# A change to a kernel

A Trainium2 kernel in raw Bass. Each change is traced through the code before it is run; then its result is given, and at the end why.

## The inputs

From the reference program:

~~~python
D_MODEL = 1024
BATCH = 1
SEQ = 512
DEPTH = 2
GRID_W = 64
CTX_LEN = 256
N_EVEN = (DEPTH + 1) // 2
N_ODD = DEPTH // 2
FOURIER_GROUPS = 4
FOURIER_DIM = 128
FOURIER_WIDTH = FOURIER_GROUPS * FOURIER_DIM
NA_HEADS = 8
NA_HEAD_DIM = 64
NA_WIDTH = NA_HEADS * NA_HEAD_DIM
NA_KH_MAX = 8
NA_KW = 16
AB_IN = FOURIER_WIDTH + 3 * NA_WIDTH
AB_OUT = FOURIER_WIDTH + NA_WIDTH
DIFF_HEADS = 8
DIFF_HEAD_DIM = 64
DIFF_V_DIM = 2 * DIFF_HEAD_DIM
DIFF_QK_WIDTH = DIFF_HEADS * 2 * DIFF_HEAD_DIM
DIFF_V_WIDTH = DIFF_HEADS * DIFF_V_DIM
ROPE_THETA = 10000.0
Q_BLOCK = 128
MLP_HIDDEN = 4 * D_MODEL
NORM_EPS = 1e-6
SUBLN_EPS = 1e-5
NEG_INF = -1e30
kernel_name = 'hybrid_fourier_natten_diffattn_dit'
_drawn_inputs = setup_inputs
def setup_inputs(seed: int = 0) -> dict:
    key = jax.random.key(seed)
    ks = jax.random.split(key, 22)
    D = D_MODEL
    def nrm(k, shape, scale):
        return jax.random.normal(k, shape, jnp.float32) * scale
    return {
        'x': nrm(ks[0], (BATCH, SEQ, D), 1.0),
        'c': nrm(ks[1], (BATCH, D), 1.0),
        'ctx': nrm(ks[2], (BATCH, CTX_LEN, D), 1.0),
        'c_ctx': nrm(ks[3], (D,), 1.0),
        'w_mod': nrm(ks[4], (DEPTH, D, 6 * D), 0.5 * D ** -0.5),
        'b_mod': nrm(ks[5], (DEPTH, 6 * D), 0.02),
        'norm_mix_g': 1.0 + nrm(ks[6], (DEPTH, D), 0.02),
        'norm_mlp_g': 1.0 + nrm(ks[7], (DEPTH, D), 0.02),
        'w_mlp_in': nrm(ks[8], (DEPTH, D, MLP_HIDDEN), D ** -0.5),
        'w_mlp_out': nrm(ks[9], (DEPTH, MLP_HIDDEN, D), MLP_HIDDEN ** -0.5),
        'w_in_ab': nrm(ks[10], (N_EVEN, D, AB_IN), D ** -0.5),
        'w_out_ab': nrm(ks[11], (N_EVEN, AB_OUT, D), AB_OUT ** -0.5),
        'na_rpb': nrm(ks[12], (N_EVEN, NA_HEADS, 2 * NA_KH_MAX - 1, 2 * NA_KW - 1), 0.1),
        'w_qkv_diff': nrm(ks[13], (N_ODD, D, 2 * DIFF_QK_WIDTH + DIFF_V_WIDTH), D ** -0.5),
        'w_out_diff': nrm(ks[14], (N_ODD, DIFF_V_WIDTH, D), DIFF_V_WIDTH ** -0.5),
        'diff_lq1': nrm(ks[15], (N_ODD, DIFF_HEAD_DIM), 0.1),
        'diff_lk1': nrm(ks[16], (N_ODD, DIFF_HEAD_DIM), 0.1),
        'diff_lq2': nrm(ks[17], (N_ODD, DIFF_HEAD_DIM), 0.1),
        'diff_lk2': nrm(ks[18], (N_ODD, DIFF_HEAD_DIM), 0.1),
        'diff_subln_g': 1.0 + nrm(ks[19], (N_ODD, DIFF_V_DIM), 0.02),
        'final_norm_g': 1.0 + nrm(ks[20], (D,), 0.02),
    }
def setup_inputs(seed=0):
    import zlib
    import numpy as np
    out = dict(_drawn_inputs(seed))
    spreads = {}
    factors = {'norm_mix_g': 8.0,
     'norm_mlp_g': 4.524,
     'na_rpb': 8.0,
     'diff_lq1': 6.785,
     'diff_lk1': 8.0,
     'diff_lq2': 7.208,
     'diff_lk2': 200.0,
     'diff_subln_g': 200.0,
     'final_norm_g': 25.963}
    for name, (base, spread) in spreads.items():
        noise = np.random.default_rng([zlib.crc32(name.encode()), seed]).standard_normal(out[name].shape)
        drawn = base * np.exp(spread * noise) if base else spread * noise
        out[name] = jnp.asarray(drawn.astype(out[name].dtype))
    for name, factor in factors.items():
        out[name] = (out[name] * factor).astype(out[name].dtype)
    return out
~~~

## The kernel

This version passes the check below. Parts that the changes do not touch are left out, as marked.

~~~python
from contextlib import ExitStack, contextmanager
import numpy as np
import concourse.bass as bass
from concourse import mybir
F32 = mybir.dt.float32
F32R = mybir.dt.float32r
ALU = mybir.AluOpType
ACT = mybir.ActivationFunctionType
AX = mybir.AxisListType
P = 128
D = 1024
KT = D // P
# ... lines 13 to 80 left out
def build(nc, t):
    ctx = ExitStack()
    with ctx:
# ... lines 84 to 152 left out
        t2h, t2l, t2f = (at(n, [P, 4, TOK // 2], dt, t2_at + o) for n, dt, o in
                         (("t2h", F32R, 0), ("t2l", F32R, half), ("t2f", F32, half)))
        t3h, t3l, t3f = (at(n, [P, 4, TOK // 2], dt, t3_at + o) for n, dt, o in
                         (("t3h", F32R, 0), ("t3l", F32R, half), ("t3f", F32, half)))
        t4h, t4l, t4f = (at(n, [P, 4, TOK // 2], dt, t4_at + o) for n, dt, o in
                         (("t4h", F32R, 0), ("t4l", F32R, half), ("t4f", F32, half)))
        t1f = at("t1f", [P, 4, TOK // 2], F32, scr + size(4, TOK))
# ... lines 160 to 262 left out
        tf_made = sem("tf_made")
        t_hi = sem("t_hi")
        t_lo = sem("t_lo")
# ... lines 266 to 293 left out
        dsteps = sem("dsteps")
# ... lines 295 to 398 left out
        EVEN = TOK // 2
# ... lines 400 to 441 left out
        H0, H1 = slice(0, EVEN), slice(EVEN, TOK)
        def quarter(b, q):
            i, tok = ((0, H1), (1, H1), (0, H0), (1, H0))[q]
# ... lines 445 to 456 left out
        def _(sp):
# ... lines 458 to 465 left out
            for dst, name in ((ident, "ident"), (lam_in, "lam"), (b_mod, "b_mod"), (gains, "gains"), (mask, "mask"),
                              (subg, "subln")):
                sp.dma_start(dst[:], t[name]).then_inc(consts_in, 16)
# ... lines 469 to 556 left out
                        load_unit(r + j)
                load_mod(cs[-1] + 1, range(4))
            for c in (8, 9):
                for k in range(4 if c == 8 else 0, 8, 2):
                    if c == 8 or k < 4:
                        load_unit(M0 + LAST_R + 4 + (k - 4 if c == 8 else 4 + k) // 2)
                    load_mod(c, (k, k + 1))
            for r in range(LAST_R + 8, LAST_R + 12):
                load_unit(M0 + r)
            sp.wait_ge(norm_rows, 6)
            sp.wait_ge(mod_done, PE_MODS + 10)
            sp.dma_start(cosb[:], t["cos"]).then_inc(table_in, 16)
            sp.dma_start(sinb[:], t["sin"]).then_inc(table_in, 16)
            for u in range(FIRST["k1"], FIRST["out1"]):
                load_unit(raw_of(u) + SLOTS)
            sp.wait_ge(kl1, 2)
            sp.dma_start(oneh[:], t["oneh"]).then_inc(oneh_in, 16)
            for u in range(FIRST["out1"], FIRST["mlp1"]):
                load_unit(raw_of(u) + SLOTS)
            sp.wait_ge(unit_done, FIRST["out1"] + 1)
            load_mod(10, range(4))
            for i in range(16):
                load_unit(raw_of(FIRST["mlp1"] + i) + SLOTS)
                if i in MOD_LATE:
                    load_mod(*MOD_LATE[i])
            with sp.Fori(1, HID_BLOCKS - 1) as b:
                for i in range(16):
                    load_unit_b(raw_of(FIRST["mlp1"] + i) + SLOTS, b)
            for i in range(16 - SLOTS):
                load_unit(raw_of(FIRST["mlp1"] + i) + SLOTS + 48)
            for k in range(KT):
                sp.wait_ge(out_made, k + 1)
                sp.dma_start(t["out"][:, k, 0:256], out_t[:, k, 0:256]).then_inc(out_stored, 16)
            for n, k in enumerate((0, 1, 5, 2, 3, 6, 4, 7)):
                if k < 5:
                    sp.wait_ge(out_made, KT + k + 1)
                else:
                    sp.wait_ge(out_pool, k - 4)
                sp.dma_start(t["out"][:, k, 256:LAT], out_t[:, k, 256:LAT]).then_inc(out_stored, 16)
            sp.wait_ge(out_stored, 32 * KT)
        @block.gpsimd
        def _(pool):
            def low(u, pieces=1, b=None):
                pool.wait_ge(hi_made, u + 1 if b is None else u + 1 + 16 * b)
                r, s = raw_of(u), u % SLOTS
                src = w_sum if r is None else raw[:, r % SLOTS]
                for p in range(pieces):
                    sl = slice(p * (1024 // pieces), (p + 1) * (1024 // pieces))
                    ins = nc.gpsimd.tensor_tensor(w_lo[:, s, sl], src[:, sl], w_hi[:, s, sl].bitcast(F32),
                                                  op=ALU.subtract)
                ins.then_inc(lo_made, 1)
            def lows(first, last, split=0):
                for u in range(first + AHEAD, last + AHEAD):
                    low(u, 4)
            def norm(i, nxt):
                if i:
                    low(nxt + AHEAD, 4)
                tok = part(i, 1)[3]
                for k in range(KT):
                    if i == 0 and k == 4:
                        low(nxt + AHEAD, 4)
                    if k == 0 or i == 0 and k == 4:
                        pool.wait_ge(h_made, step(i, 1, k))
                    pool.wait_ge(hh_made, step(i, 1, k) + 1)
                    nc.gpsimd.tensor_tensor(h_lo[:, k, tok], tmp_b[:, k % 2, tok], h_hi[:, k, tok].bitcast(F32),
                                            op=ALU.subtract).then_inc(h_made, 1)
            def first_mlp():
                def summed(dst, a, b, op):
                    for p in range(4):
                        sl = slice(256 * p, 256 * p + 256)
                        ins = nc.gpsimd.tensor_tensor(dst[:, sl], a[:, sl], b[:, sl], op=op)
                    ins.then_inc(w_sums, 1)
                for w in range(4, 8):
                    low(M0 + w, 4)
                for b in range(1, BLOCKS):
                    w, r, n = M0 + block_first(b), M0 + block_raw(b), 4 * (b - 1)
                    a11, a21, a12, a22 = (raw[:, (r + j) % SLOTS] for j in range(4))
                    def raw_here(j):
                        pool.wait_ge(raw_in[(r + j) % SLOTS], 16 * ((r + j) // SLOTS + 1))
                    def outer_sums():
# ... lines 637 to 643 stand in the diff
                        raw_here(0)
                        pool.wait_ge(w_sums, n + 1)
                        summed(a21, a11, a21, ALU.subtract)
                    if b < 7:
                        outer_sums()
                    low(w, 4)
                    pool.wait_ge(w_sums, n + 2)
                    pool.wait_ge(lo_made, w + 1)
                    summed(a11, w_sum, a11, ALU.subtract)
                    low(w + 1, 4)
                    raw_here(2)
                    pool.wait_ge(w_sums, n + 3)
                    pool.wait_ge(lo_made, w + 2)
                    summed(w_sum, a12, a11, ALU.subtract)
                    for j in range(2, 11 if b < 6 else 7):
                        low(w + j, 4)
                for w in range(8):
                    low(M0 + LAST_W + w, 4)
                for u in range(AHEAD):
                    low(M1 + u, 4)
            def mlp():
                u0 = FIRST["mlp1"] + AHEAD + 1
                with pool.Fori(0, HID_BLOCKS - 1) as b:
                    for i in range(16):
                        low(u0 + i, 4, b)
                for i in range(15 - AHEAD):
                    low(u0 + 48 + i, 4)
            for u in range(AHEAD):
                low(u, 4)
            norm(0, FIRST["f"])
            lows(FIRST["f"] + 1, FIRST["out0"] - 2)
            def bias_masked(hp):
                pool.wait_ge(bias_in[hp % 2], 32 * (hp // 2 + 1))
                for i in range(2):
                    bv = bias[:, hp % 2, i].rearrange("p v (c r) -> p v c r", r=ROWS)
                    for v in range(3):
                        ins = nc.gpsimd.tensor_tensor(bv[:, v], mask[:, v].unsqueeze(2).broadcast_to([P, 32, ROWS]),
                                                      bv[:, v], op=ALU.subtract)
                ins.then_inc(bias_ok, 1)
                pool.wait_ge(bias_ok, hp + 1)
            def bias_low(hp, v):
                for i in range(2):
                    pool.wait_ge(bh_made, 6 * hp + 2 * v + i + 1)
                    nc.gpsimd.tensor_tensor(bias_lo[:, hp % 2, i, v], bias[:, hp % 2, i, v], bias_hi[i][v][:].bitcast(F32),
                                            op=ALU.subtract).then_inc(bl_made, 1)
            def heads_low(hp):
                if hp == 1:
                    pool.wait_ge(unit_done, FIRST["out0"])
                pool.wait_ge(qh_made, hp + 1)
                nc.gpsimd.tensor_tensor(q_lo[hp][:], q0[:, hp], q_hi[hp][:].bitcast(F32), op=ALU.subtract).then_inc(ql_made, 1)
                pool.wait_ge(kh_made, hp + 1)
                nc.gpsimd.tensor_tensor(k_lo[hp][:], k0[:, hp], k_hi[hp][:].bitcast(F32), op=ALU.subtract).then_inc(kl_made, 1)
            def out_low(j):
                hp, sl = j // 3, slice(256 * (j % 3), 256 * (j % 3) + 256)
                pool.wait_ge(oh_made, j + 1)
                nc.gpsimd.tensor_tensor(o0_lo[:, hp, sl], o0_raw[j % 2][:], o0_hi[:, hp, sl].bitcast(F32),
                                        op=ALU.subtract).then_inc(ol_made, 1)
            heads_low(0)
            bias_masked(0)
            lows(FIRST["out0"] - 2, FIRST["out0"] - 1)
            for v in range(3):
                bias_low(0, v)
            lows(FIRST["out0"] - 1, FIRST["out0"])
            for hp in range(HPAIRS):
                more = hp + 1 < HPAIRS
                if more:
                    bias_masked(hp + 1)
                if hp:
                    out_low(3 * hp - 3)
                if more:
                    bias_low(hp + 1, 0)
                if hp:
                    out_low(3 * hp - 2)
                if more:
                    heads_low(hp + 1)
                    bias_low(hp + 1, 1)
                if hp:
                    out_low(3 * hp - 1)
                if more:
                    bias_low(hp + 1, 2)
# ... lines 724 to 779 left out
        def _(act):
# ... lines 781 to 798 left out
            def first_mlp():
                def turn_high(j, dst, src):
                    act.wait_ge(tf_made, (2, 3, 2, 4)[j])
                    nc.scalar.activation(dst, src, ACT.Copy).then_inc(t_hi, 1)
# ... lines 803 to 818 left out
                turn_high(0, h_hi[:, 0:4, H1], t1f[:])
                turn_high(1, t2h[:], t2f[:])
                turn_high(2, t3h[:], t3f[:])
                turn_high(3, t4h[:], t4f[:])
# ... lines 823 to 1010 left out
            for name, dst, scale in (("q0", q0, -1.0 / 8), ("k0", k0, 1.0)):
                for i in range(4):
# ... lines 1013 to 1015 left out
                    for bank, c0, n in even:
                        ins = nc.scalar.activation(dst[:, i, c0:c0 + n], ps[:, 2 * (u % 2) + bank, 0:n],
# ... lines 1018 to 1200 left out
        def _(dve):
            st = Steps(dve, dsteps)
            V = nc.vector
            tt = V.tensor_tensor
            def mod_step(c, k):
# ... lines 1206 to 1208 left out
                for v in range(vs):
                    if k == 0:
                        ins = V.tensor_scalar(mod_acc[:, v], w, cact[:, 0, v:v + 1], None, ALU.mult)
                    else:
                        dve.wait_ge(dsteps, st.n + 1 - vs)
                        ins = V.scalar_tensor_tensor(out=mod_acc[:, v], in0=w, scalar=cact[:, k, v:v + 1],
                                                     in1=mod_acc[:, v], op0=ALU.mult, op1=ALU.add)
# ... lines 1216 to 1219 left out
                if k == KT - 1:
                    st.wait(V.tensor_copy(acc_hi[:, 0:vs], mod_acc[:, 0:vs]))
                    tt(acc_lo[:, 0:vs], mod_acc[:, 0:vs], acc_hi[:, 0:vs].bitcast(F32), op=ALU.subtract).then_inc(mod_summed, 1)
            def early_steps(m, ks):
                acc = early_acc[m % 2]
                for k in ks:
                    dve.wait_ge(big_in[2][k // 4], mod_slot(m)[1])
                    for v in range(2):
                        if k == 0:
                            ins = V.tensor_scalar(acc[:, v], mod_w[2][:, k], cact[:, 0, v:v + 1], None, ALU.mult)
                        else:
                            dve.wait_ge(dsteps, st.n - 1)
                            ins = V.scalar_tensor_tensor(out=acc[:, v], in0=mod_w[2][:, k], scalar=cact[:, k, v:v + 1],
                                                         in1=acc[:, v], op0=ALU.mult, op1=ALU.add)
# ... lines 1234 to 1238 left out
            def early_split(m):
                st.wait(V.tensor_copy(acc_hi[:], early_acc[m % 2][:]))
                tt(early_lo[m % 2][:], early_acc[m % 2][:], acc_hi[:].bitcast(F32), op=ALU.subtract).then_inc(mod_summed, 1)
# ... lines 1242 to 1247 left out
            def extract(m, bank, buf, vs):
                idb = ident[:].unsqueeze(1).broadcast_to([P, 4, P])
                acc = buf[:].rearrange("p v (c q) -> p v c q", c=4)
                for v in range(vs):
                    ins = tt(acc[:, v], ps[:, bank + v].rearrange("p (c q) -> p c q", c=4), idb, op=ALU.mult)
# ... lines 1253 to 1255 left out
                st.wait(V.tensor_reduce(modr[:, 0:vs], acc[:, 0:vs], AX.X, ALU.add))
                for v in range(vs):
                    ins = tt(mods[:, m, v], modr[:, v], b_mod[:, m], op=ALU.add)
                ins.then_inc(mod_done, 1)
            def scales(i, halves=(0, 1)):
                m = 12 * (i // 2) + 2 * (1 + 3 * (i % 2))
                vs = 2 if i < 3 else 1
                for a in halves:
                    dve.wait_ge(mod_done, (2 + 2 * a, PE_MODS, PE_MODS + 10, PE_MODS + 10)[i])
                    st.wait(V.scalar_tensor_tensor(out=gs[:, i, 0:vs, 4 * a:4 * a + 4], in0=mods[:, m + a, 0:vs, :], scalar=1.0,
                                                   in1=gains[:, i, 4 * a:4 * a + 4].unsqueeze(1).broadcast_to([P, vs, 4]),
                                                   op0=ALU.add, op1=ALU.mult))
            def sum_squares(i, m):
# ... lines 1269 to 1272 left out
                else:
                    dve.wait_ge(sq_summed, WHOLE[i] + m)
                    tt(ssum[:, 0:n], ssum[:, 0:n], tmp_b[:, m % 2, 0:n], op=ALU.add).then_inc(sq_summed, 1)
            def sum_part(i, m, j):
# ... lines 1277 to 1281 left out
                tt(ssum[:, tok], ssum[:, tok], tmp_b[:, m % 2, tok], op=ALU.add).then_inc(sqp_summed[j], 1)
# ... lines 1283 to 1289 left out
            def add_part(i, m, j):
# ... lines 1291 to 1298 left out
                V.scalar_tensor_tensor(out=x[:, m, cols], in0=ps[:, 2 * (u % 2) + j, 0:width(cols)],
                                       scalar=gate((i - 1) // 2, 2 if i % 2 else 5, v, m), in1=x[:, m, cols],
                                       op0=ALU.mult, op1=ALU.add).then_inc(x_added if j else first_added, 1)
# ... lines 1302 to 1309 left out
            def h_low(i, k):
# ... lines 1311 to 1314 left out
                V.scalar_tensor_tensor(out=h_lo[:, k, tok], in0=tmp_a[:, k % 2, tok], scalar=gate(i // 2, 3 * (i % 2), v, k),
                                       in1=h_hi[:, k, tok].bitcast(F32), op0=ALU.add, op1=ALU.subtract).then_inc(h_made, 1)
# ... lines 1317 to 1338 left out
                h_low(i, 0)
                add_part(i, 6, 1)
                t_part(i, 0, 2)
                h_low(i, 1)
                sum_part(i, 6, 1)
                t_part(i, 0, 3)
                h_low(i, 2)
                add_part(i, 7, 1)
                t_part(i, 0, 4)
                h_low(i, 3)
                sum_part(i, 7, 1)
                t_part(i, 0, 5)
                h_low(i, 4)
                t_part(i, 0, 6)
                h_low(i, 5)
                norm_root(i, 1)
                t_part(i, 0, 7)
                h_low(i, 6)
                h_low(i, 7)
                for k in range(KT):
                    t_part(i, 1, k)
            def first_norm(half):
                ks = range(4 * half, 4 * half + 4)
                for k in ks:
                    t_part(0, 0, k)
                    if k > ks[0]:
                        h_low(0, k - 1)
                h_low(0, ks[-1])
                for k in ks:
                    t_part(0, 1, k)
            def result(j, k):
                cols = part(4, j)[2]
                V.scalar_tensor_tensor(out=out_t[:, k, cols], in0=xl[:, k, cols], scalar=gains[:, 4, k:k + 1],
                                       in1=ps[:, 6 + j, 0:width(cols)], op0=ALU.mult, op1=ALU.mult).then_inc(out_made, 1)
            def last_tail():
                tail(4)
                sum_part(4, 5, 1)
                dve.wait_ge(lo_made, UNITS)
                dve.wait_ge(norm_rows, 9)
                for m in (6, 7):
                    for k in range(3 * m - 18, 3 * m - 15):
                        result(0, k)
                    add_part(4, m, 1)
                    if m < KT - 1:
                        sum_part(4, m, 1)
                norm_root(4, 1)
                for k in (6, 7):
                    result(0, k)
                dve.wait_ge(norm_rows, 10)
                dve.wait_ge(rows_copied, 1)
                for k in range(5):
                    result(1, k)
            def add_x(layer, units, par, i, m, count):
                dve.wait_ge(unit_done, units)
                add_pieces(layer, par, i, m, count)
            def add_pieces(layer, par, i, m, count):
                if not isinstance(count, int) or count:
                    dve.wait_ge(x_added, count)
                pieces = [(xl[:, i], 0, 0, slice(0, LAT))]
                if layer == 0:
                    pieces = [(xl[:, i, 0:EVEN], 0, 0, slice(0, EVEN)), (xl[:, i, EVEN:LAT], 0, 1, slice(0, LAT - EVEN)),
                              (xc[:, i], 1, 1, slice(LAT - EVEN, EVEN))]
                for x, v, bank, cols in pieces:
                    ins = V.scalar_tensor_tensor(out=x, in0=ps[:, 2 * par + bank, cols], scalar=gate(layer, m, v, i),
                                                 in1=x, op0=ALU.mult, op1=ALU.add)
                ins.then_inc(x_added, 1)
            def hidden(b, i):
                a, n = ha(1, b, i), LAT
                dve.wait_ge(relu_made, a + 1)
                if i >= 2:
                    dve.wait_ge(hid_made, a - 1)
                ins = tt(tmp_b[:, i % 2, 0:n], tmp_a[:, i % 2, 0:n], tmp_a[:, i % 2, 0:n], op=ALU.mult)
                ins.then_inc(relu_used, 1)
                dve.wait_ge(relu_used, a + 1)
                st.wait(V.tensor_copy(hid_hi[:, i, 0:n], tmp_b[:, i % 2, 0:n]))
                tt(hid_lo[:, i, 0:n], tmp_b[:, i % 2, 0:n], hid_hi[:, i, 0:n].bitcast(F32),
                   op=ALU.subtract).then_inc(hid_made, 1)
            def first_mlp():
                def turn_low(j, lo, src, hi):
                    dve.wait_ge(t_hi, j + 1)
# ... lines 1419 to 1433 stand in the diff
                def first_low(i):
# ... lines 1435 to 1441 stand in the diff
                for i in range(3):
                    first_low(i)
# ... lines 1444 to 1452 stand in the diff
                    for j in (0, 1, 3):
                        dve.wait_ge(raw_in[(r + j) % SLOTS], 16 * ((r + j) // SLOTS + 1))
                    dve.wait_ge(lo_made, M0 + block_first(b - 1) + 4)
                    tt(w_sum[:], a21, a22, op=ALU.add).then_inc(w_sums, 1)
                    dve.wait_ge(w_sums, n + 1)
                    tt(a21, a11, a21, op=ALU.subtract).then_inc(w_sums, 1)
                def add_tile(b, m):
                    w = M0 + block_first(b) + (7 if b else 4) + m // 2
                    if m % 2:
                        dve.wait_ge(unit_done, w + 1)
                    else:
                        dve.wait_ge(tile_done, 4 * b + m // 2 + 1)
                    add_pieces(0, 2 + m % 2, m, 5, xa(0, b, m))
                def steps(c, ks):
# ... lines 1467 to 1482 stand in the diff
                        dve.wait_ge(unit_done, M0 + block_first(b) + p + 1)
                        dve.wait_ge(s_copied, 3 * (b - 1) + (3, 2, 1)[q])
                        if q < 2 and b < 7:
                            dve.wait_ge(x_added, xa(0, min(b, 6) - 1, 7) + 1)
                        elif q < 2:
                            dve.wait_ge(hq_made, 4 * b)
                        tt(quarter_ps(b, q), part_ps(b, side), quarter(b, q)[2], op=ALU.add).then_inc(s_added, 1)
                    def low(q):
                        hi, lo, _ = quarter(b, q)
                        dve.wait_ge(hq_hi, 4 * b + q + 1)
                        tt(lo, quarter_ps(b, q), hi.bitcast(F32), op=ALU.subtract).then_inc(hq_made, 1)
                    early = 4 if b < 5 else 6
                    steps(c, range(early))
                    joined(1, 3, 0)
                    steps(c, range(early, early + 1))
                    low(0)
                    joined(0, 4, 1)
                    steps(c, range(early + 1, early + 2))
                    if b == 6:
                        outer_sums(7)
                    low(1)
                    if b == 6:
                        extract_late(c, 4)
                    joined(1, 5, 2)
                    low(2)
                    low(3)
                    if b < 5:
                        for m in range(8):
                            add_tile(b, m)
                            if m < 2:
                                steps(c, range(6 + m, 7 + m))
                            if m == 4:
                                extract_late(c, 0)
                    elif b == 5:
                        add_tile(b, 0)
                        add_tile(b, 1)
                        extract_late(c, 0)
                        for m in range(2, 6):
                            steps(c + 1, range(2 * m - 4, 2 * m - 2))
                            add_tile(b, m)
                        add_tile(b, 6)
                        extract_late(c + 1, 0)
                        add_tile(b, 7)
                for m in range(4):
                    add_x(0, M0 + LAST_W + m + 1, (M0 + LAST_W + m) % 2, m, 5, ADDED[2] + m)
                    if m == 0:
                        extract_late(7, 4)
                        steps(8, range(4))
                    elif m == 1:
                        steps(8, range(4, 8))
                    elif m == 2:
                        extract_late(8, 4)
                        steps(9, range(6))
                    if m:
                        sum_squares(2, m - 1)
                steps(9, range(6, 8))
            def mlp():
                u0 = FIRST["mlp1"]
                def blk(b, first, last):
                    for i in range(12 if last else 16):
                        u = u0 + i
                        if i < 8:
                            hidden(b, i)
                        else:
                            if first and i in (8, 12):
                                dve.wait_ge(mod_done, PE_MODS + i // 4 + 9)
                            add_x(1, u + 16 * b + 1, u % 2, i - 8, 5, xa(1, b, i - 8))
                            if last and i > 8:
                                sum_squares(4, i - 9)
                        if first:
                            if 2 <= i < 6:
                                mod_step(10, 2 * i - 4)
                                mod_step(10, 2 * i - 3)
                            elif i == 7:
                                extract_late(10, 6)
                            elif i in (8, 9):
                                for k in range(4 * i - 32, 4 * i - 28):
                                    mod_step(11, k)
                            elif i == 10:
                                extract_late(11, 6)
# ... lines 1563 to 1574 left out
            st.wait(V.tensor_scalar(ctmp[:], ctmp[:], 1.0, None, ALU.add))
            st.wait(V.reciprocal(ctmp[:], ctmp[:]))
            st.wait(tt(cact[:], cond[:], ctmp[:], op=ALU.mult))
            V.tensor_copy(cact_wide[:, :, 0:2], cact[:]).then_inc(cact_ok, 1)
            def half_add(m):
                dve.wait_ge(half_turned, half_index(m) + 1)
                c = chunk_of(m)
                tt(mods[:, c], ps[:, mod_banks(m)[1], 0:8].rearrange("p (c v) -> p v c", v=2),
                   b_mod[:, c].unsqueeze(1).broadcast_to([P, 2, 4]), op=ALU.add).then_inc(mod_done, 1)
            dve.wait_ge(x_in, 32)
            tt(ssum[:, 0:LAT], xl[:, 0], xl[:, 0], op=ALU.mult).then_inc(sq_made, 1)
            tt(ssum[:, LAT:TOK], xc[:, 0], xc[:, 0], op=ALU.mult).then_inc(sq_summed, 1)
# ... lines 1587 to 1590 left out
            tt(lam_t[0:HD, 0:2], lam[:, :, 0], lam[:, :, 1], op=ALU.mult).then_inc(lam_ok, 1)
            V.tensor_reduce(group_sum[:], ident[:].rearrange("p (g v) -> p v g", g=4)[:, 0:2], AX.X, ALU.add).then_inc(group_ok, 1)
# ... lines 1593 to 1611 left out
            def f_low(i):
                u = FIRST["f"] + i
                dve.wait_ge(f_hi_s, i + 1)
                for bank, c0, n, cols in f_parts(i):
                    ins = tt(cols(f_lo), f_ps(i, bank, c0, n), cols(f_hi).bitcast(F32), op=ALU.subtract)
# ... lines 1617 to 1625 left out
            tt(dft_lo[:], dft_raw[:], dft_hi[:].bitcast(F32), op=ALU.subtract).then_inc(dft_lo_s, 1)
# ... lines 1627 to 1637 left out
            for m in range(4):
                dve.wait_ge(u_hi_s, m + 1)
                tt(u_pair(u_lo, 4 + m // 2, m % 2), ps[:, V_BANK[m]], u_pair(u_hi, 4 + m // 2, m % 2).bitcast(F32),
                   op=ALU.subtract).then_inc(u_lo_s, 1)
            for p in range(5):
                if p < 4:
# ... lines 1644 to 1646 left out
                    for e in range(2):
                        tt(u_pair(u_sum, 2 * half + e, g), u_pair(u_sum, 2 * half + 1, g), ps[:, V_BANK[(5 + 2 * p) % 6]],
                           op=ALU.subtract if e else ALU.add).then_inc(u_sum_s, 1)
                if p:
                    g, half = fold(p - 1)
                    for e in range(2):
                        dve.wait_ge(u_hi_s, 3 + 2 * p + e)
                        tt(u_pair(u_lo, 2 * half + e, g), u_pair(u_sum, 2 * half + e, g),
                           u_pair(u_hi, 2 * half + e, g).bitcast(F32), op=ALU.subtract).then_inc(u_lo_s, 1)
            scales(1)
            for g in range(2):
                dve.wait_ge(y_hi_s, 1 + g)
                sl = slice(2 * g, 2 * g + 2)
                tt(y_lo[:, sl, LAT:TOK], ps[:, 4 + g].rearrange("p (g c) -> p g c", g=2),
                   y_hi[:, sl, LAT:TOK].bitcast(F32), op=ALU.subtract).then_inc(y_lo_s, 1)
            for e in range(2):
                for g in range(4):
                    dve.wait_ge(y_hi_s, 3 + 4 * e + (g | 1))
                    tt(y_half(y_lo, g, e), y_ps(g, e), y_half(y_hi, g, e).bitcast(F32),
# ... lines 1666 to 1681 left out
            def out_scaled(j):
                dve.wait_ge(rows_out, j + 1)
                tt(o0_raw[j % 2][:], ps[:, 6 + j % 2, 0:256], o0_raw[j % 2][:], op=ALU.mult).then_inc(od_made, 1)
# ... lines 1685 to 1711 left out
            for i in range(16):
                u = FIRST["k1"] + i
                src = ps[:, 2 * (i % 3), 0:LAT]
                dst = k1[:, i, 0:LAT] if i < 8 else q1[:, i - 8]
# ... lines 1716 to 1722 left out
                st.wait(tt(dst, rt[:, 1], rt[:, 2], op=ALU.add))
# ... lines 1724 to 1741 left out
            def combine(n):
                d = 29 + 2 * (n % 3)
                V.scalar_tensor_tensor(out=aprob[:, n % 3, 0], in0=aprob[:, n % 3, 1], scalar=stat[:, d:d + 1],
                                       in1=aprob[:, n % 3, 0], op0=ALU.mult, op1=ALU.add).then_inc(a1, 1)
# ... lines 1746 to 1763 left out
            def head_scales(g):
# ... lines 1765 to 1767 left out
                tt(sub_rl[:, g], sub_r[:, 1, g], sub_rh[:, g].bitcast(F32), op=ALU.subtract).then_inc(sub_rec, 1)
            head_scales(0)
            for h in range(HEADS + 1):
                if h == 5:
                    head_scales(1)
                if h < HEADS:
# ... lines 1774 to 1776 left out
                    tt(sub_x[:, h % 2], o_raw[:, h], ps[:, 4 + h % 2], op=ALU.mult).then_inc(sub_t, 1)
# ... lines 1778 to 1792 left out
        def _(pe):
# ... lines 1794 to 1939 left out
            def first_mlp():
# ... lines 1941 to 1943 left out
                def second(b, before_tile):
                    for n in range(4):
# ... lines 1946 to 1948 left out
                        for m, c in ((0, 1), (1, 1), (0, 0), (1, 0)) if n == 0 else ((0, 0), (0, 1), (1, 0), (1, 1)):
# ... lines 1950 to 1952 left out
                            for k in range(4):
# ... lines 1954 to 1958 left out
                                cols = (H0, H1)[c]
# ... lines 1960 to 1974 left out
                operands = (lambda k: (h_hi[:, k, H0], h_lo[:, k, H0]), lambda k: (h_hi[:, k, H1], h_lo[:, k, H1]),
                            lambda k: (t2h[:, k], t2l[:, k]), lambda k: (h_hi[:, 4 + k, H1], h_lo[:, 4 + k, H1]),
                            lambda k: (t3h[:, k], t3l[:, k]), lambda k: (h_hi[:, 4 + k, H0], h_lo[:, 4 + k, H0]),
# ... lines 1978 to 1993 left out
                for b in range(1, BLOCKS):
# ... lines 1995 to 1998 left out
                    for p in range(7):
                        if b == 1 and p in (1, 2, 4, 6):
                            pe.wait_ge(t_lo, {1: 1, 2: 2, 4: 3, 6: 4}[p])
# ... lines 2002 to 2543 left out
~~~

## The check

Each version is built for the chip and then run in the instruction-level simulator with its race detector on. The run must end, and the outputs must be finite and agree with the reference within bounds. A version can fail by a data race, a semaphore race, a deadlock, NaN or inf, wrong values, a read of memory that it has not written, or a refusal by the build. The simulator fills memory that was never written with NaN and refuses most reads of bytes that still belong to an earlier tile.

## Change 1, to the kernel above

~~~diff
--- before.py
+++ after.py
@@ -637,7 +637,7 @@
                         raw_here(1)
                         raw_here(3)
                         if b == 1:
-                            pool.wait_ge(t_lo, 2)
+                            pool.wait_ge(t_lo, 1)
                         else:
                             pool.wait_ge(lo_made, M0 + block_first(b - 1) + 4)
                         summed(w_sum, a21, a22, ALU.add)
@@ -1419,15 +1419,15 @@
                     tt(lo, src, hi.bitcast(F32), op=ALU.subtract).then_inc(t_lo, 1)
                 def half_f(j, i, tok):
                     return (h_lo if i else h_hi)[:, 4 * j:4 * j + 4, tok].bitcast(F32)
-                def difference(dst, spare, j0, tok0, j1, tok1):
+                def differ(dst, spare, j0, tok0, j1, tok1):
                     tt(dst, half_f(j0, 0, tok0), half_f(j1, 0, tok1), op=ALU.subtract).then_inc(dsteps, 1)
                     st.n = st.n + 1
                     st.wait(tt(spare, half_f(j0, 1, tok0), half_f(j1, 1, tok1), op=ALU.subtract))
-                    tt(dst, dst, spare, op=ALU.add).then_inc(tf_made, 1)
+                def join(dst, other):
+                    tt(dst, dst, other, op=ALU.add).then_inc(tf_made, 1)
                 def less(dst, src, n, j, tok):
                     dve.wait_ge(tf_made, n)
                     st.wait(tt(dst, half_f(j, 0, tok), src, op=ALU.subtract))
-                    tt(dst, dst, half_f(j, 1, tok), op=ALU.add).then_inc(tf_made, 1)
                 def first_square(i):
                     dve.wait_ge(relu0_made, i + 1)
                     tt(hidl_f[:, i], hidl_f[:, i], hidl_f[:, i], op=ALU.mult).then_inc(sq0_made, 1)
@@ -1435,7 +1435,8 @@
                     dve.wait_ge(hq_hi, i + 1)
                     tt(hidl[:, i], hidl_f[:, i], hidh[:, i].bitcast(F32), op=ALU.subtract).then_inc(hq_made, 1)
                 dve.wait_ge(h_made, step(1, 1, KT - 1) + 1)
-                difference(t1f[:], t4f[:], 0, H1, 0, H0)
+                differ(t1f[:], t4f[:], 0, H1, 0, H0)
+                join(t1f[:], t4f[:])
                 first_square(0)
                 first_square(1)
                 first_square(2)
@@ -1444,9 +1445,7 @@
                 first_square(3)
                 first_low(3)
                 dve.wait_ge(tf_made, 1)
-                difference(t3f[:], t4f[:], 1, H1, 0, H1)
-                less(t2f[:], t1f[:], 1, 1, H1)
-                less(t4f[:], t2f[:], 3, 1, H0)
+                differ(t3f[:], t4f[:], 1, H1, 0, H1)
                 def outer_sums(b):
                     r, n = M0 + block_raw(b), 4 * (b - 1)
                     a11, a21, _, a22 = (raw[:, (r + j) % SLOTS] for j in range(4))
@@ -1467,16 +1466,22 @@
                     for k in ks:
                         mod_step(c, k)
                 add_tile(0, 0)
+                join(t3f[:], t4f[:])
+                add_tile(0, 1)
+                less(t2f[:], t1f[:], 1, 1, H1)
+                join(t2f[:], half_f(1, 1, H1))
+                add_tile(0, 2)
                 turn_low(0, h_lo[:, 0:4, H1], t1f[:], h_hi[:, 0:4, H1])
+                add_tile(0, 3)
+                less(t4f[:], t2f[:], 3, 1, H0)
+                add_tile(0, 4)
                 turn_low(1, t2l[:], t2f[:], t2h[:])
-                add_tile(0, 1)
-                add_tile(0, 2)
+                add_tile(0, 5)
+                join(t4f[:], half_f(1, 1, H0))
                 turn_low(2, t3l[:], t3f[:], t3h[:])
-                add_tile(0, 3)
-                add_tile(0, 4)
+                add_tile(0, 6)
+                add_tile(0, 7)
                 turn_low(3, t4l[:], t4f[:], t4h[:])
-                for m in range(5, 8):
-                    add_tile(0, m)
                 for b in range(1, BLOCKS):
                     c = MOD_OF[b][0]
                     def joined(side, p, q):
~~~

### Trace

1. The diff, hunk by hunk.
- Pool, `outer_sums` at b=1: the wait before `summed(w_sum, a21, a22, ALU.add)` drops from `t_lo` 2 to 1.
- Vector helpers: `difference` becomes `differ` (two subtractions) and `join` (the addition that increments `tf_made`). `less` loses its closing addition.
- First use: `differ(t1f, t4f, 0, H1, 0, H0)` then `join(t1f, t4f)`.
- After `first_low(3)`: only `differ(t3f, t4f, 1, H1, 0, H1)` stays. The t2f and t4f work moves down.
- The remaining additions, `less` calls and `turn_low` calls are interleaved with the eight `add_tile(0, m)`. Buffers: t1f to t4f, t2l/t3l/t4l, h_lo and h_hi. Semaphores: `tf_made`, `t_hi`, `t_lo`, `dsteps`, `x_added`.

2. Are the values and the numbering of `tf_made` kept? The order of joins is t1f (1), t3f (2), t2f (3), t4f (4). ACT waits `(2, 3, 2, 4)[j]`: j=0 for t1f at 2, j=1 for t2f at 3, j=2 for t3f at 2, j=3 for t4f at 4. Each source is finished at its count. The removed addition was `dst + half_f(j, 1, tok)`. The replacements are `join(t2f[:], half_f(1, 1, H1))` and `join(t4f[:], half_f(1, 1, H0))`, with the same j and tok as their `less`. All four sums survive.

3. Does a join read something not yet landed? The Trainium skill's Vector engine page warns that DRAIN does not make a same-engine read-after-write safe, so each needs a wait. `differ` increments `dsteps` on its first instruction, advances `st.n`, and puts the second under `st.wait`. The text of `Steps` is left out; by its uses it increments and waits for the running count, which then covers both subtractions. `join(t1f, t4f)` and `join(t3f, t4f)` follow such a wait. `less` ends in `st.wait`, so `join(t2f, ...)` and `join(t4f, ...)` read a landed dst. Between `less(t4f, ...)` and its join stand only `add_tile` and `turn_low(1)`, which do not write t4f.

4. Is t4f, the spare, overwritten while still wanted? First use: `join(t1f, t4f)` reads it and brings `tf_made` to 1; `dve.wait_ge(tf_made, 1)` stands before `differ(t3f, t4f, ...)`. Second use: `join(t3f, t4f)` reads it and brings 2. The next writer, `less(t4f, t2f, 3, 1, H0)`, first waits `tf_made` 3, and all four increments come from the in-order Vector queue. That read is over.

5. Aliases: t2l and t2f both lie at `t2_at + half`, and likewise for t3 and t4. So `turn_low(1)` destroys t2f. The last other reader of t2f is `less(t4f, t2f, ...)`, issued earlier and finished by its own `st.wait`. The ACT reader is covered by `t_hi` 2 inside `turn_low`. The subtraction is in place on identical addresses, as src and lo agree. For t3, nothing but `turn_low(2)` and turn_high(2) reads t3f. For t4, `turn_low(3)` waits `t_hi` 4, and ACT waited `tf_made` 4, so the join has landed.

6. Do the sources of the turns land before Vector reads them? t1f: `tf_made` 1 was waited before. t2f: `less(t4f, ...)` waited 3 before `turn_low(1)`. t3f: the same wait of 3 covers 2. No gap.

7. Is h overwritten too early? turn_high(0) writes `h_hi[:, 0:4, H1]` and `turn_low(0)` writes the same part of h_lo. Readers: `differ(t1f, ...)` and `differ(t3f, ..., 0, H1)`, both complete before `join(t3f, t4f)` brings `tf_made` to 2, for which turn_high(0) waits. The moved `less` and `join` instructions read tiles 4 to 7 (j=1), outside 0:4. TensorE's block-0 reads of h are finished before `first_low(3)` and `add_tile(0, 0)`, as before, and both turns now run later, never earlier.

8. Is `t_lo` 1 enough for w_sum? The declaration of w_sum is left out. If it shares bytes with t1f, the last readers are turn_high(0), covered by `t_hi` 1 inside `turn_low(0)`, and `turn_low(0)` itself, whose completion is `t_lo` 1. The other reader, `less(t2f, t1f, 1, 1, H1)`, now finishes under `st.wait` before `turn_low(0)` is issued. Between `t_lo` 1 and 2 only t2 buffers are turned, and t2l/t2h are operands of TensorE in later blocks (`lambda k: (t2h[:, k], t2l[:, k])`), so w_sum can hardly lie there while being rewritten per block. t4f and t3f, likewise operands, fall to the same reasoning. Nothing printed needs the second count.

9. Can the interleaving deadlock? `add_tile(0, m)` waits on TensorE:
- m=0: `tile_done` 1; m=1: `unit_done` M0+5; m=2: `tile_done` 2; m=3: `unit_done` M0+6.
- m=4: `tile_done` 3; m=5: `unit_done` M0+7; m=6: `tile_done` 4; m=7: `unit_done` M0+8.

Now `tf_made` 2 follows m=0, 3 follows m=1, 4 follows m=5; `t_lo` 1 follows m=3's predecessor m=2. Pool runs `low(M0 + w, 4)` for w=4 to 7 before b=1, so its `t_lo` 1 wait does not hold back the low parts of block 0's second product. TensorE's `t_lo` waits are at `b == 1` and p = 1, 2, 4, 6, inside the loop over blocks from 1. Whether block 0's `second` is called before that loop is in left-out lines, but no printed wait of `second` names `t_lo`.

10. The ACT side of the same question: turn_high(3) now blocks ACT until m=5 is added, which needs units up to M0+6. Their high parts come from ACT. If ACT made them after its turns, a cycle would close: turn_high(0) waits `tf_made` 2, behind `tile_done` 1, behind the high part of M0+4. The deciding lines, 803 to 818, are left out. The printed four turns stand in a row after those sixteen lines, and `first_low` needs ACT's `hq_hi` 1 to 4 before any of this, so the block-0 hidden work lies in front. The cycle cannot be shown from the printed lines.

11. Do the moved adds alter a count or a bank? They run in the same m order, so `xa(0, 0, m)` matches `x_added`. Banks are `2 * par + bank` with par 2 or 3, hence 4 to 7, freed in the same order. The new joins touch SBUF only, with two F32 inputs of full 128 partitions in the same quadrant, which is legal for Vector; `half_f` already bitcasts to F32.

12. Correction to step 9: `t_lo` 1 comes directly after `add_tile(0, 2)`, before m=3. The conclusion stands.

13. Weighing: values, counts and aliases close. The riskiest access is Pool's write of w_sum after only `t_lo` 1, closed for t1f by `turn_low(0)` following the waited `less(t2f, t1f, ...)`. What stays open is the unseen order of ACT's high parts against its turns, where a deadlock would arise. The forecast is a pass.

Verdict before the run: it passes the check (chance of passing: 81 in 100).

### Result

The version passed the check. It also gave the right result on a Trainium2 chip.

## Why change 1 passed

A near version failed with a data race:

~~~text
RaceCondition: Single-core race (core 0)
READ(t2f_98) without proper synchronization with prior op WRITE(t2l_97) which is DVE instruction #428, but this READ is only synchronized with DVE instructions through #427.
Prior Instruction I-5422 : DVE TensorTensor wait:S[t_hi]>=2 out=[dt.float32r@t2l_97_set:[[1536, 128], [1, 1536]]] in=[dt.float32@t2f_98_set:[[1536, 128], [1, 1536]], dt.float32@t2h_96_set:[[1536, 128], [1, 1536]]] op=AluOpType.subtract  update:S[t_lo]++1
[cut]
~~~

From that version to this one:

~~~diff
--- before.py
+++ after.py
@@ -638,5 +638,5 @@
                         raw_here(3)
                         if b == 1:
-                            pool.wait_ge(t_lo, 2)
+                            pool.wait_ge(t_lo, 1)
                         else:
                             pool.wait_ge(lo_made, M0 + block_first(b - 1) + 4)
@@ -1474,7 +1474,7 @@
                 turn_low(0, h_lo[:, 0:4, H1], t1f[:], h_hi[:, 0:4, H1])
                 add_tile(0, 3)
+                less(t4f[:], t2f[:], 3, 1, H0)
+                add_tile(0, 4)
                 turn_low(1, t2l[:], t2f[:], t2h[:])
-                add_tile(0, 4)
-                less(t4f[:], t2f[:], 3, 1, H0)
                 add_tile(0, 5)
                 join(t4f[:], half_f(1, 1, H0))
~~~

`t2f` and `t2l` lie on the same bytes: both are placed at `t2_at + o` with `o` equal to `half`. So `turn_low(1, t2l[:], t2f[:], t2h[:])` overwrites `t2f` in place, and `less(t4f[:], t2f[:], 3, 1, H0)` must have read it before. In this version `less` stands first, its read ends under `st.wait`, then `add_tile(0, 4)` and the turn follow. The write therefore comes after a finished read.

The near version has the turn first. Its message names the pair: the write of `t2l_97`, Vector instruction #428, and a read of `t2f_98` synchronized only through #427. The only wait in `less` before its read is `dve.wait_ge(tf_made, n)` with 3, which the earlier `join(t2f[:], half_f(1, 1, H1))` meets; it says nothing of the turn. Even ordered, that read would have found the low part instead of `t2f`.

The rule that a same-engine read-after-write on Vector needs synchronization, such as a wait, comes from the message and from the Trainium skill's Vector engine page.

The other hunk lowers Pool's wait to `t_lo` 1. The run reports nothing against it; the placement of `w_sum` is not printed.

The trace in hindsight. Step 5 decided it: it named the shared bytes of `t2l` and `t2f` and closed them with `less` being issued earlier and finished by `st.wait`; the near version breaks exactly that.

Step 9 is true in "`t_lo` 1 follows m=3's predecessor m=2": `turn_low(0)` does stand after `add_tile(0, 2)`, so step 12 corrects nothing but the wording. No number is wrong. Step 5 is too narrow in saying that nothing but the two turns reads `t3f`: `join(t3f[:], t4f[:])` reads it as well, but that read is over once `tf_made` reaches 2, before either turn.

Steps 8, 9 and 10 rested on left-out lines: where `w_sum` lies, block 0's `second`, and the order of ACT's high parts and turns. Step 8's "can hardly lie there" is a guess. The pass settles the simulator's side of these: no race over `w_sum` and no cycle.

To carry over. When instructions over tiles that share bytes are reordered on the Vector queue, check that each read of the old name is finished before the in-place write under the other name, and which wait proves it.
